# A change to a kernel

A Trainium2 kernel in raw Bass. Each change is traced through the code before it is run; then its result is given, and at the end why.

## The inputs

From the reference program:

~~~python
D_MODEL = 1024
BATCH = 1
SEQ = 256
DEPTH = 2
CHUNK = 64
WINDOW = 128
WIN_CHUNKS = WINDOW // CHUNK
WIN_KEYS = WIN_CHUNKS * CHUNK
ATTN_WIDTH = D_MODEL // 2
POOL_WIDTH = D_MODEL - ATTN_WIDTH
HEAD_DIM = 64
N_Q_HEADS = ATTN_WIDTH // HEAD_DIM
N_KV_HEADS = 2
Q_PER_KV = N_Q_HEADS // N_KV_HEADS
KV_WIDTH = N_KV_HEADS * HEAD_DIM
POOL_WINDOWS = (2, 4, 8, 16)
N_POOL_GROUPS = len(POOL_WINDOWS)
POOL_GROUP_WIDTH = POOL_WIDTH // N_POOL_GROUPS
IN_WIDTH = ATTN_WIDTH + 2 * KV_WIDTH + POOL_WIDTH
D_FF = 2816
N_EXPERTS = 8
TOP_K = 2
N_DENSE = (DEPTH + 1) // 2
N_MOE = DEPTH // 2
RMS_EPS = 1e-6
kernel_name = "hybrid_swa_sink_pool_moe_sandwich"
_drawn_inputs = setup_inputs
def setup_inputs(seed: int = 0) -> dict:
    key = jax.random.key(seed)
    ks = jax.random.split(key, 20)
    f = jnp.float32
    def nrm(k, shape, fan_in):
        return jax.random.normal(k, shape, f) * (fan_in ** -0.5)
    def gain(k, shape):
        return 1.0 + 0.1 * jax.random.normal(k, shape, f)
    return {
        "x": jax.random.normal(ks[0], (BATCH, SEQ, D_MODEL), f),
        "pre_mix_gain": gain(ks[1], (DEPTH, D_MODEL)),
        "w_in": nrm(ks[2], (DEPTH, D_MODEL, IN_WIDTH), D_MODEL),
        "attn_sinks": jax.random.normal(ks[3], (DEPTH, N_Q_HEADS), f),
        "pool_w": nrm(ks[4], (DEPTH, N_POOL_GROUPS, POOL_GROUP_WIDTH, POOL_GROUP_WIDTH), POOL_GROUP_WIDTH),
        "pool_scale": gain(ks[5], (DEPTH, POOL_WIDTH)),
        "attn_out_gain": gain(ks[6], (DEPTH, ATTN_WIDTH)),
        "pool_out_gain": gain(ks[7], (DEPTH, POOL_WIDTH)),
        "w_out": nrm(ks[8], (DEPTH, D_MODEL, D_MODEL), D_MODEL),
        "post_mix_gain": gain(ks[9], (DEPTH, D_MODEL)),
        "pre_ffn_gain": gain(ks[10], (DEPTH, D_MODEL)),
        "post_ffn_gain": gain(ks[11], (DEPTH, D_MODEL)),
        "dense_w_gate": nrm(ks[12], (N_DENSE, D_MODEL, D_FF), D_MODEL),
        "dense_w_up": nrm(ks[13], (N_DENSE, D_MODEL, D_FF), D_MODEL),
        "dense_w_down": nrm(ks[14], (N_DENSE, D_FF, D_MODEL), D_FF),
        "moe_router": nrm(ks[15], (N_MOE, D_MODEL, N_EXPERTS), D_MODEL),
        "moe_w_gate": nrm(ks[16], (N_MOE, N_EXPERTS, D_MODEL, D_FF), D_MODEL),
        "moe_w_up": nrm(ks[17], (N_MOE, N_EXPERTS, D_MODEL, D_FF), D_MODEL),
        "moe_w_down": nrm(ks[18], (N_MOE, N_EXPERTS, D_FF, D_MODEL), D_FF),
    }
def setup_inputs(seed=0):
    import zlib
    import numpy as np
    out = dict(_drawn_inputs(seed))
    spreads = {}
    factors = {}
    for name, (base, spread) in spreads.items():
        noise = np.random.default_rng([zlib.crc32(name.encode()), seed]).standard_normal(out[name].shape)
        drawn = base * np.exp(spread * noise) if base else spread * noise
        out[name] = __import__('jax').numpy.asarray(drawn.astype(out[name].dtype))
    for name, factor in factors.items():
        out[name] = (out[name] * factor).astype(out[name].dtype)
    return out
~~~

## The kernel

This version passes the check below. Parts that the changes do not touch are left out, as marked.

~~~python
from contextlib import ExitStack
import concourse.bass as bass
from concourse import mybir
F32 = mybir.dt.float32
F32R = mybir.dt.float32r
I32 = mybir.dt.int32
ACT = mybir.ActivationFunctionType
ALU = mybir.AluOpType
AX = mybir.AxisListType
P = 128
EPS = 1e-6
CHUNK = 64
# ... lines 13 to 16 left out
FAR = 2.0 ** 100
NOT_CHOSEN = -4096.0
PRE_MIX, POOL, ATTN, POST_MIX, PRE_FFN, POST_FFN = range(6)
T_MIX, T_OUT, T_FFN = range(3)
B_GU, B_TP, B_MISC, B_Y = 0, 2, 3, 4
B_HT, B_XG = 6, 7
# ... lines 23 to 29 stand in the diff
                post_mix_gain, pre_ffn_gain, post_ffn_gain, dense_w_gate, dense_w_up, dense_w_down, moe_router,
                moe_w_gate, moe_w_up, moe_w_down, out):
    _, S, D = x.shape
    DEPTH = w_in.shape[0]
    E, _, F = moe_w_gate.shape[1:]
    KT = D // P
    TT = S // P
    FC = 256
    NCH = F // FC
# ... lines 39 to 41 left out
    assert (S, D, TT, KT, DEPTH) == (256, 1024, 2, 8, 2) and NCH * FC == F and NCH % 2 == 1 and E % 2 == 0
    W_IN_USES, W_OUT_USES = 3, 2
    MIX_USES = W_IN_USES + W_OUT_USES
# ... lines 45 to 48 left out
    RAW = [(0, T_MIX, 0), (0, T_MIX, 1), (0, T_FFN, 0), (0, T_FFN, 1), (1, T_MIX, 0), (1, T_MIX, 1)]
    SCALED = [(0, T_OUT, 0), (0, T_OUT, 1), (1, T_OUT, 0), (1, T_OUT, 1), (1, T_FFN, 0), (1, T_FFN, 1)]
    GAIN_COLS = {(0, T_MIX): 0, (1, T_MIX): KT, (0, T_FFN): 2 * KT}
# ... lines 52 to 64 left out
    WIDE = 2 * FC
# ... lines 66 to 93 left out
    with ExitStack() as ctx:
        def sb(name, shape, dt=F32, at=ctx):
            return at.enter_context(nc.sbuf_tensor(name, shape, dt))
        def sem(name):
            return ctx.enter_context(nc.semaphore(name))
        lead = sb("lead", [P, 96])
        raw_gu = sb("raw_gu", [P, 2, KT, 2 * FC])
        raw_d = sb("raw_d", [P, 2, 2, D])
        hi_gu = sb("hi_gu", [P, 2, KT, 2 * FC], F32R)
        lo_gu = sb("lo_gu", [P, 2, KT, 2 * FC], F32R)
# ... lines 104 to 109 left out
        x_res = sb("x_res", [P, TT, D])
# ... lines 111 to 114 left out
        xt_hi = sb("xt_hi", [P, KT, S], F32R)
        xt_lo = sb("xt_lo", [P, KT, S], F32R)
        gains = [sb(f"gains{i}", [P, D]) for i in range(3)]
        pool_w_sb = sb("pool_w_sb", [P, NG, P])
        ident = sb("ident", [P, P])
# ... lines 120 to 128 left out
        gain_cols = sb("gain_cols", [P, 3 * KT])
# ... lines 130 to 203 left out
        before = sb("before", [P, P], F32R)
# ... lines 205 to 228 left out
        def down_split(hi_not_lo, q, r):
            if in_gate_up_slot(q, r):
                at = flat_piece(hi_gu if hi_not_lo else lo_gu, piece_slot(q, PIECES + r - (NCH - 2)))
# ... lines 232 to 238 left out
        flat_ht_lo = ht_lo[:].rearrange("p k s -> p (k s)")
        ps = ctx.enter_context(nc.psum_tensor("ps", [P, 8, 512], F32))
        def banks(b, n):
            return ps[:, b:b + n, :].rearrange("p b c -> p (b c)")
        x0_loaded = [sem(f"x0_loaded{n}") for n in range(2)]
        x1_loaded = sem("x1_loaded")
# ... lines 245 to 250 stand in the diff
        out_lo_half = sem("out_lo_half")
        mix_rows_loaded = sem("mix_rows_loaded")
        ffn_rows_loaded = sem("ffn_rows_loaded")
        gain_cols_turned = sem("gain_cols_turned")
        gain_cols_ready = sem("gain_cols_ready")
        zeros_warm = sem("zeros_warm")
        raw_turned = sem("raw_turned")
        raw_hi_done = sem("raw_hi_done")
        raw_lo_done = sem("raw_lo_done")
# ... lines 260 to 397 left out
        def piece(parity, h, columns=None):
            if columns is None:
                return (slice(None), parity, slice(h * KT // 2, (h + 1) * KT // 2))
            return (slice(None), parity, slice(None), slice(columns, columns + FC))
# ... lines 402 to 404 left out
        M_KV, M_U0, M_Q0, M_Q1, M_U1A, M_U1B, M_OUT0A, M_OUT0B, M_OUT1A, M_OUT1B = range(2 * MIX_USES)
        def mix_piece(l, m):
            slot, h = use_mix(l, m // 2) % 2, m % 2
            if m < M_U1A:
                return slot, h, (slice(None), slot, slice(None), slice(h * FC, (h + 1) * FC))
            if m < M_OUT0A:
                return slot, h, (slice(None), slot, slice(h * KT // 2, (h + 1) * KT // 2), slice(0, FC))
# ... lines 412 to 417 stand in the diff
        def out_half(l, half):
            slot, h, _ = mix_piece(l, M_OUT0B)
            return (slice(None), slot, slice(h * KT // 2 + 2 * half, h * KT // 2 + 2 * half + 2))
        block = ctx.enter_context(nc.Block())
        @block.sync
        def _(sp):
# ... lines 424 to 426 left out
            W_IN_COLUMNS = {M_KV: HALF, M_U0: HALF + 2 * P, M_Q0: 0, M_Q1: FC, M_U1A: HALF + 4 * P, M_U1B: HALF + 4 * P}
            def load_mix(l, m):
                slot, h, _ = mix_piece(l, m)
                base = 2 * use_mix(l, 0)
                if m in (M_KV, M_U0):
                    free = base - 2
                elif m in (M_Q0, M_Q1):
                    free = base
                elif m in (M_U1A, M_U1B):
                    free = mix_count(l, M_U0)
                elif m in (M_OUT0A, M_OUT0B):
# ... lines 438 to 443 left out
                if m < M_U1A:
                    to, c0, n = slice(h * FC, (h + 1) * FC), W_IN_COLUMNS[m], FC
                elif m < M_OUT0A:
                    to, c0, n = slice(0, FC), W_IN_COLUMNS[m], FC
# ... lines 448 to 450 left out
                if l == 0 and m in (M_KV, M_U0):
                    if m == M_U0:
                        sp.dma_start(raw_gu[:, slot, 0:KT // 2, to],
                                     w[0:KT // 2 * P, c0:c0 + n].rearrange("(k p) n -> p k n", p=P)
                                     ).then_inc(first_loaded[m], 16)
# ... lines 456 to 524 left out
            for n in range(2):
                cols = slice(n * HALF, (n + 1) * HALF)
                sp.dma_start(x_res[:, 0, cols], x[0, 0:P, cols]).then_inc(x0_loaded[n], 16)
            load_mix(0, M_KV)
            sp.dma_start(x_res[:, 1, :], x[0, P:2 * P, :]).then_inc(x1_loaded, 16)
# ... lines 530 to 569 left out
        def _(pool):
# ... lines 571 to 627 left out
            pool.memset(ident[:], 0.0).then_inc(const_made, 1)
# ... lines 629 to 702 left out
        def _(act):
            act.dma_start(gain_rows[:, 0, :], pre_mix_gain.rearrange("l (k p) -> (l k) p", p=P)).then_inc(mix_rows_loaded, 16)
            act.dma_start(raw_gu[:, mix_piece(0, M_KV)[0], 0:KT // 2, 0:FC],
                          w_in[0][0:KT // 2 * P, HALF:HALF + FC].rearrange("(k p) n -> p k n", p=P)
                          ).then_inc(first_loaded[M_KV], 16)
            act.dma_start(gain_rows[0:KT, 1, :], pre_ffn_gain[0:1, :].rearrange("l (k p) -> (l k) p", p=P)
                          ).then_inc(ffn_rows_loaded, 16)
            def split_gu(c, use, parity, h, level, columns=None):
# ... lines 711 to 713 left out
                act.copy(hi_gu[at], raw_gu[at]).then_inc(gu_hi_done, 1)
            def split_half(m, half):
                slot, h, _ = mix_piece(0, m)
                at = (slice(None), slot, slice(half * KT // 2, (half + 1) * KT // 2), slice(h * FC, (h + 1) * FC))
                if half == 0:
                    act.wait_ge(first_loaded[m], 16)
                    act.copy(hi_gu[at], raw_gu[at]).then_inc(first_hi, 1)
# ... lines 721 to 726 stand in the diff
                if m in (M_Q0, M_Q1) and l:
                    act.wait_ge(d_used, NCH)
                elif m in (M_U1A, M_U1B):
                    act.wait_ge(kv_mm, TT * (l + 1))
                elif m in (M_OUT0A, M_OUT0B):
                    act.wait_ge(q_mm, 2 * (l + 1))
                elif m in (M_OUT1A, M_OUT1B):
                    act.wait_ge(u_mm, 2 * TT * (l + 1))
                act.copy(hi_gu[at], raw_gu[at]).then_inc(gu_hi_done, 1)
            def split_q0(l):
                slot, h, _ = mix_piece(l, M_Q0)
# ... lines 738 to 740 left out
                act.copy(hi_gu[q_half(l, 0)], raw_gu[q_half(l, 0)]).then_inc(q_hi_half, 1)
                act.copy(hi_gu[q_half(l, 1)], raw_gu[q_half(l, 1)]).then_inc(gu_hi_done, 1)
            def split_out0b(l, half):
                slot, h, _ = mix_piece(l, M_OUT0B)
                act.wait_ge(gu_loaded[slot][h], 32 * (use_mix(l, M_OUT0B // 2) // 2 + 1))
                act.wait_ge(q_mm, 2 * (l + 1))
                act.copy(hi_gu[out_half(l, half)], raw_gu[out_half(l, half)]
                         ).then_inc(gu_hi_done if half else out_hi_half, 1)
            def split_first(l, j):
# ... lines 750 to 756 left out
                act.copy(hi_gu[at], raw_gu[at]).then_inc(gu_hi_done, 1)
# ... lines 758 to 763 left out
            def norm_by_halves(l, n, t, b, junk_rows=junk_squares, ready=lambda h: None):
# ... lines 765 to 773 left out
                act.activation(sum_sq[:, at], second, ACT.Identity, scale=1.0 / D, bias=eps[:, 0:1]).then_inc(sq_done, 1)
                act.wait_ge(sq_done, idx + 1)
                act.activation(root[:, at], first, ACT.Sqrt, scale=1.0 / D, bias=sum_sq[:, at]).then_inc(root_done, 1)
            def transposed(l, n, t):
                act.wait_ge(tr_done, tr_id(l, n, t) + 1)
                act.copy(xt_hi[:, :, t * P:(t + 1) * P],
                         banks(B_XT[n][t], 2).rearrange("p (k s) -> p k s", k=KT)).then_inc(xt_hi_done, 1)
            def raw_high(l, n, t, h):
                act.wait_ge(gain_cols_ready, 1 if (l, n) == (0, T_MIX) else 2)
                act.wait_ge(raw_turned, 2 * raw_id(l, n, t) + h + 1)
                for k in range(h * 4, h * 4 + 4):
                    at = GAIN_COLS[l, n] + k
                    last = act.activation(xt_hi[:, k, t * P:(t + 1) * P],
                                          ps[:, B_XT[n][t] + h, (k % 4) * P:(k % 4 + 1) * P], ACT.Copy,
                                          scale=gain_cols[:, at:at + 1])
                last.then_inc(raw_hi_done, 1)
# ... lines 790 to 793 left out
            def copy_kv(l, t):
                act.wait_ge(kv_mm, TT * l + t + 1)
                r = scale_of(norm_id(l, PRE_MIX, t))
                act.activation(k_rows[:, t, :, :, :], ps[:, B_KV[t], 0:P].rearrange("p (g a d) -> p g a d", g=2, a=1)
                               .broadcast_to([P, 2, 2, HEAD_DIM]), ACT.Copy, scale=r).then_inc(kv_copied, 1)
                act.activation(v_rows[:, t, :, 0:HEAD_DIM], ps[:, B_KV[t], P:2 * P].rearrange("p (g d) -> p g d", g=2),
                               ACT.Copy, scale=r).then_inc(kv_copied, 1)
# ... lines 801 to 809 left out
            def softmax(l, t):
                act.wait_ge(top_ready, TT * l + t + 1)
                for s in range(N_HEADS):
                    act.activation(probs[t][:, s, :], scores_at(t, s), ACT.Exp,
                                   bias=neg_top[:, t, s:s + 1], scale=HEAD_DIM ** -0.5).then_inc(exp_done, 1)
                act.wait_ge(gap_ready, TT * l + t + 1)
                act.activation(sink_exp[:, t, :], sink_gap[:, t, :], ACT.Exp).then_inc(sink_exp_done, 1)
            def copy_probs(l, t):
                act.wait_ge(probs_turned, TT * l + t + 1)
                act.copy(probs[t][:, 0:4, :], ps[:, B_SCORES[t], :].rearrange("p (h k) -> p h k", h=4)
# ... lines 820 to 827 left out
            def pre_mix(l, t):
                if l:
                    act.wait_ge(x_updated, TT * (2 * l - 1) + t + 1)
                elif t:
# ... lines 832 to 835 left out
                norm(norm_id(l, PRE_MIX, t), x_res[:, t, :], rows[:, t, :], D)
# ... lines 837 to 842 left out
            def pre_ffn(l, t):
                act.wait_ge(x_updated, TT * 2 * l + t + 1)
                norm(norm_id(l, PRE_FFN, t), x_res[:, t, :], rows[:, t, :], D)
            def post_ffn(t):
                act.wait_ge(*((ffn_tile0, 1) if t == 0 else (d_used, NCH)))
                norm_by_halves(0, POST_FFN, t, B_Y + 2 * t)
# ... lines 849 to 856 stand in the diff
                    raw_high(l, T_MIX, 1, 1)
                    split_half(M_U0, 0)
                    split_half(M_U0, 1)
                    split_q0(l)
                    pre_mix(l, 0)
                    pre_mix(l, 1)
                    split_mix(l, M_Q1)
                else:
                    post_ffn(0)
                    raw_high(l, T_MIX, 0, 0)
                    raw_high(l, T_MIX, 0, 1)
                    post_ffn(1)
                    split_q0(l)
                    raw_high(l, T_MIX, 1, 0)
                    raw_high(l, T_MIX, 1, 1)
# ... lines 872 to 879 left out
                act.copy(scale_rows[:], ps[:, B_SCALES, 0:S]).then_inc(scales_copied, 1)
                if l == 0:
                    act.copy(gain_cols[:, 2 * KT:3 * KT], ps[:, B_SCALES, S:S + KT]).then_inc(gain_cols_ready, 1)
                act.wait_ge(k_turned, l + 1)
                act.copy(k_t[:], ps[:, B_KT, :].rearrange("p (g s) -> p g s", g=2)).then_inc(k_copied, 1)
# ... lines 885 to 919 left out
                act.copy(router[:, :, 0, :], router_raw[:]).then_inc(router_hi_done, 1)
# ... lines 921 to 929 left out
            def first_silu(idx):
# ... lines 931 to 934 left out
                act.activation(silu[:, place, :], ps[:, FIRST_BANKS[idx], 0:FC], ACT.Silu,
                               scale=scale_of(norm_id(0, PRE_FFN, t))).then_inc(silu_done, 1)
            def network():
                def split_d(c, m):
# ... lines 939 to 942 left out
                    for k in range(2):
                        act.copy(hi_d[:, k, :], raw_d[:, c % 2, k, :]).then_inc(d_hi_done, 1)
                def turn(chunk, to=ht_hi):
                    act.wait_ge(h_turned, chunk + 1)
                    act.copy(to[:], ps[:, B_TP, :].rearrange("p (k s) -> p k s", k=2)).then_inc(ht_hi_done, 1)
# ... lines 948 to 956 left out
                def step(c, use, chunk, m=None):
# ... lines 958 to 965 left out
                    for t in range(TT):
# ... lines 967 to 973 left out
                        act.activation(silu[:, t, :], ps[:, B_GU + t, 0:FC], ACT.Silu,
                                       scale=scale_of(norm_id(0, PRE_FFN, t))).then_inc(silu_done, 1)
                def tail(chunk):
                    act.wait_ge(d_loaded[chunk % 2], 16 * (chunk // 2 + 1))
                    act.wait_ge(gu_used, NCH)
                    for k in range(2):
                        act.copy(last_down(hi_gu, k), raw_d[:, chunk % 2, k, :]).then_inc(d_hi_done, 1)
# ... lines 981 to 986 left out
            def split_piece(i, q, j):
# ... lines 988 to 994 left out
                act.copy(flat_piece(hi_gu, slot), flat_piece(raw_gu, slot)).then_inc(gu_hi_done, 1)
            def split_down(i, q, r, between=None):
# ... lines 997 to 1002 left out
                for k in range(2):
                    if k and between:
                        between()
                    act.copy(down_split(True, q, r)[:, k, :], raw_d[:, b, k, :]).then_inc(d_hi_done, 1)
            def hidden_hi(i, q, c):
# ... lines 1008 to 1010 left out
                act.copy(flat_ht_hi[:, 0:w], ps[:, B_HT, 0:w]).then_inc(ht_hi_done, 1)
# ... lines 1012 to 1024 left out
            def copy_y(i, q):
# ... lines 1026 to 1029 left out
                act.copy(y_sb[:], banks(B_Y, 2)).then_inc(y_copied, 1)
# ... lines 1031 to 1054 left out
            def experts():
# ... lines 1056 to 1060 left out
                act.copy(onehot_last[:], ps[:, B_TP, 0:S]).then_inc(last_copied, 1)
# ... lines 1062 to 1072 left out
                for r in range(2, NCH - 1):
# ... lines 1074 to 1079 left out
                    if r in (8, 9):
                        t = r - 8
                        act.wait_ge(early_summed, t + 1)
                        act.copy(early_hi[:, t, :], acc[:, t, :]).then_inc(early_hi_done, 1)
# ... lines 1084 to 1091 left out
                act.activation(half_of(xt_hi, 0)[:, 0:4, :], ps[:, B_Y, :].rearrange("p (k s) -> p k s", k=4), ACT.Copy,
                               scale=slot_gate[:, 0:1]).then_inc(last_hi_done, 1)
                act.wait_ge(d_used, down_of(0, q, NCH))
                act.activation(half_of(xt_hi, 0)[:, 4:8, :], ps[:, B_Y + 1, :].rearrange("p (k s) -> p k s", k=4), ACT.Copy,
                               scale=slot_gate[:, 0:1]).then_inc(last_hi_done, 1)
                return count
            def overflow_experts():
                act.wait_ge(last_lo_done, 2)
                act.copy(spare[:, 2:3], eps[:, 0:1]).then_inc(y_copied, 1)
                with act.Fori(0, E // 2) as i:
                    for q in (E, E + 1):
                        e = i * 2 + (q - E)
                        act.wait_ge(rows_picked, e + 1)
                        act.copy(picked[:], banks(B_HT, 2)).then_inc(picked_copied, 1)
# ... lines 1106 to 1117 left out
                        act.copy(y_sb[:], banks(B_Y, 2)).then_inc(y_copied, 1)
# ... lines 1119 to 1137 left out
        def _(pe):
# ... lines 1139 to 1142 left out
            def turn_rows(l, n, t):
                pe.wait_ge(rows_ready, tr_id(l, n, t) + 1)
                for k in range(KT):
                    last = pe.transpose(ps[:, B_XT[n][t] + k // 4, (k % 4) * P:(k % 4 + 1) * P],
                                        rows[:, t, k * P:(k + 1) * P], ident[:])
                last.then_inc(tr_done, 1)
            def warm(times):
                zeros = hi_gu[:, 1, KT - 1, :]
                for _ in range(times):
                    pe.matmul(ps[:, B_WARM, :], zeros[:, 0:P], zeros, start=True, stop=True)
            def turn_gains():
                pe.wait_ge(mix_rows_loaded, 16)
                pe.transpose(ps[:, B_GAIN_COLS, 0:2 * KT], gain_rows[:, 0, :], ident[0:2 * KT, 0:2 * KT]
                             ).then_inc(gain_cols_turned, 1)
            def turn_raw(l, n, t, between=None):
                first = (l, n) == (0, T_MIX)
                if not first:
                    pe.wait_ge(x_half_updated, raw_id(l, n, t) - 1)
                elif t:
                    pe.wait_ge(x1_loaded, 16)
                for k in range(KT):
                    if between and k == KT // 2:
                        between()
                    if not first and k == KT // 2:
# ... lines 1167 to 1174 stand in the diff
                pe.wait_ge(raw_lo_done, KT * raw_id(l, n, t) + k + 1)
            def spread_scales(l):
                if l == 0:
                    pe.wait_ge(ffn_rows_loaded, 16)
                    pe.transpose(ps[:, B_SCALES, S:S + KT], gain_rows[0:KT, 1, :], ident[0:KT, 0:KT])
                pe.wait_ge(rstd_done, norm_id(l, PRE_MIX, TT - 1) + 1)
                for t in range(TT):
                    r = rstd[:, norm_column(norm_id(l, PRE_MIX, t))]
                    last = pe.transpose(ps[:, B_SCALES, t * P:(t + 1) * P], r.broadcast_to([P, P]), ident[:])
                last.then_inc(scales_spread, 1)
            def tokens_times(l, slot, c0, t, o, ready):
                a = slice(t * P, (t + 1) * P)
                for k in range(KT):
                    ready(k)
                    last = mm3(o, xt_hi[:, k, a], xt_lo[:, k, a], hi_gu[:, slot, k, c0:c0 + FC],
                               lo_gu[:, slot, k, c0:c0 + FC], k == 0, k == KT - 1)
                return last
            def cols_times(slot, c0, o, ready=lambda k: None):
                for k in range(KT):
                    ready(k)
                    last = mm3(o, hi_gu[:, slot, k, c0:c0 + P], lo_gu[:, slot, k, c0:c0 + P], xt_hi[:, k, :],
# ... lines 1196 to 1202 stand in the diff
            def kv(l, t, between=None):
                def ready(k):
# ... lines 1205 to 1211 stand in the diff
                def ready(k):
                    if between and k == KT // 2:
                        between()
                    if (n, t) == (0, 0) and k % (KT // 2) == 0:
                        weights_ready(l, M_U0, k)
                slot = use_mix(l, 2 * n) % 2
                last = tokens_times(l, slot, (FC, 0)[n], t, ps[:, B_U[t], n * FC:(n + 1) * FC], ready)
                last.then_inc(u_mm, 1)
            def q(l, n):
                def ready(k):
                    if k == 0 and n == 0:
                        pe.wait_ge(q_lo_half, l + 1)
                    elif k % (KT // 2) == 0:
                        pe.wait_ge(gu_lo_done, mix_count(l, (M_Q0, M_Q1)[n]))
                for m in range(2):
                    last = cols_times(use_mix(l, 1) % 2, n * FC + m * P, ps[:, B_Q[n], m * S:(m + 1) * S], ready)
                last.then_inc(q_mm, 1)
            def turn_keys(l):
                pe.wait_ge(kv_copied, 2 * TT * (l + 1))
                for g in range(2):
                    for t in range(TT):
                        last = pe.transpose(in_order(ps[:, B_KT, g * S:(g + 1) * S], t),
                                            k_rows[:, t, g, :, :].rearrange("p a d -> p (a d)"), ident[:])
# ... lines 1235 to 1287 left out
            def out_products(l, t, n, after):
                slot = use_mix(l, W_IN_USES + n) % 2
                a = slice(t * P, (t + 1) * P)
                for k in range(KT):
                    if t == 0 and n == 0 and k == KT // 2:
                        pe.wait_ge(out_lo_half, l + 1)
                    elif t == 0 and n == 0 and k == KT - 2:
                        pe.wait_ge(gu_lo_done, mix_count(l, M_OUT0B))
                    elif t == 0 and k % (KT // 2) == 0:
                        pe.wait_ge(gu_lo_done, mix_count(l, M_OUT0A + 2 * n + k // (KT // 2)))
                    last = mm3(ps[:, B_OUT[t] + n, :], xt_hi[:, k, a], xt_lo[:, k, a], hi_gu[:, slot, k, :],
                               lo_gu[:, slot, k, :], k == 0, k == KT - 1)
                    if k == KT - 1:
                        if n == 1:
                            last.then_inc(out_mm, 1)
                        elif t == 1:
                            last.then_inc(w_out_used, 1)
                    if k in after:
                        after[k]()
            def xt_ready(l, n, t):
                pe.wait_ge(xt_lo_done, tr_id(l, n, t) + 1)
            def mixing(l):
# ... lines 1310 to 1316 stand in the diff
                    u(l, 0, 0)
                else:
                    kv(l, 0)
                    u(l, 0, 0, lambda: turn_raw(l, T_MIX, 1))
                    kv(l, 1)
                q(l, 0)
# ... lines 1323 to 1570 left out
            def scatter_last(t, n):
# ... lines 1572 to 1576 left out
                pe.matmul(o, picks, half_of(xt_lo, 0)[:, ks, :], start=False, stop=True).then_inc(last_scattered, 1)
# ... lines 1578 to 1698 left out
        def _(dve):
# ... lines 1700 to 1709 left out
            def split_mix(l, m):
                dve.wait_ge(gu_hi_done, mix_count(l, m))
                at = mix_piece(l, m)[2]
                dve.tensor_tensor(lo_gu[at], raw_gu[at], hi_gu[at].bitcast(F32), ALU.subtract
                                  ).then_inc(gu_lo_done, 1)
            def split_q0(l, half):
# ... lines 1716 to 1720 left out
                dve.tensor_tensor(lo_gu[at], raw_gu[at], hi_gu[at].bitcast(F32), ALU.subtract
                                  ).then_inc(gu_lo_done if half else q_lo_half, 1)
            def split_out0b(l, half):
# ... lines 1724 to 1728 left out
                dve.tensor_tensor(lo_gu[at], raw_gu[at], hi_gu[at].bitcast(F32), ALU.subtract
                                  ).then_inc(gu_lo_done if half else out_lo_half, 1)
            def split_half(m, half):
                slot, h, _ = mix_piece(0, m)
                at = (slice(None), slot, slice(half * KT // 2, (half + 1) * KT // 2), slice(h * FC, (h + 1) * FC))
                if half == 0:
                    dve.wait_ge(first_hi, m + 1)
                else:
                    dve.wait_ge(gu_hi_done, mix_count(0, m))
                dve.tensor_tensor(lo_gu[at], raw_gu[at], hi_gu[at].bitcast(F32), ALU.subtract
                                  ).then_inc(first_lo if half == 0 else gu_lo_done, 1)
            def raw_low(l, n, t, h):
                dve.wait_ge(raw_hi_done, 2 * raw_id(l, n, t) + h + 1)
                for k in range(h * 4, h * 4 + 4):
                    at = GAIN_COLS[l, n] + k
                    dve.scalar_tensor_tensor(xt_lo[:, k, t * P:(t + 1) * P],
# ... lines 1745 to 1750 stand in the diff
                dve.tensor_tensor(q_t[:, 2 * n:2 * n + 2, :], ps[:, B_Q[n], :].rearrange("p (m s) -> p m s", m=2),
                                  scale_rows[:].rearrange("p (a s) -> p a s", a=1).broadcast_to([P, 2, S]), ALU.mult
                                  ).then_inc(q_copied, 1)
            def split_first(l, j):
                if l:
                    split_piece(0, 0, j)
# ... lines 1757 to 1764 left out
            def low_part(l, tr, t):
                dve.wait_ge(xt_hi_done, tr_id(l, tr, t) + 1)
                dve.tensor_tensor(xt_lo[:, :, t * P:(t + 1) * P],
                                  banks(B_XT[tr][t], 2).rearrange("p (k s) -> p k s", k=KT),
                                  xt_hi[:, :, t * P:(t + 1) * P].bitcast(F32), ALU.subtract
                                  ).then_inc(xt_lo_done, 1)
            def pre_norm(l, n, t):
# ... lines 1772 to 1774 left out
                dve.scalar_tensor_tensor(rows[:, t, :], x_res[:, t, :], r, gains[s][:], ALU.mult, ALU.mult
                                         ).then_inc(rows_ready, 1)
            def weighted_halves(l, n, t, b, to=rows):
                s, fill = gain_of(l, n)
                dve.wait_ge(gain_loaded[s], gain_level(s, fill))
                for h in range(2):
# ... lines 1781 to 1783 left out
                    dve.tensor_tensor(to[:, t, cols], ps[:, b + h, :], gains[s][:, cols], ALU.mult).then_inc(vec_step, 1)
# ... lines 1785 to 1795 left out
            def post_norm(l, n, t, src):
# ... lines 1797 to 1800 left out
                dve.tensor_tensor(x_res[:, t, :], x_res[:, t, :], rows[:, t, :], ALU.add).then_inc(x_updated, 1)
# ... lines 1802 to 1815 left out
            def attention_max(l, t):
# ... lines 1817 to 1823 left out
                dve.tensor_scalar(neg_top[:, t, :], top[:, t, :], -1.0, None, ALU.mult).then_inc(top_ready, 1)
                dve.tensor_tensor(by(sink_gap), sink, by(top), ALU.subtract).then_inc(gap_ready, 1)
# ... lines 1826 to 1829 left out
            def attention_out(l, t):
# ... lines 1831 to 1836 left out
                dve.tensor_tensor(rows[:, t, 0:HALF].rearrange("p (m r d) -> p m r d", r=2, d=HEAD_DIM),
                                  mixed[:, :, :, 0:HEAD_DIM].rearrange("p r m d -> p m r d"),
                                  inv_denom[:, t, :].rearrange("p (r m a) -> p m r a", r=2, a=1)
                                  .broadcast_to([P, 4, 2, HEAD_DIM]), ALU.mult).then_inc(attn_scaled, 1)
# ... lines 1841 to 1844 left out
            def pool_out(l, t):
# ... lines 1846 to 1848 left out
                dve.tensor_tensor(rows[:, t, HALF:D], ps[:, B_POOL_OUT, :], gains[s][:, 0:HALF], ALU.mult
                                  ).then_inc(pool_scaled, 1)
            def head_norm(l, n, t):
# ... lines 1852 to 1854 left out
                r = scale_of(norm_id(l, n, t))
                ins = dve.scalar_tensor_tensor(rows[:, t, c0:c0 + HALF], rows[:, t, c0:c0 + HALF], r,
                                               gains[s][:, c0:c0 + HALF], ALU.mult, ALU.mult)
                if n == ATTN:
                    ins.then_inc(rows_ready, 1)
                else:
# ... lines 1861 to 1868 stand in the diff
                    raw_low(l, T_MIX, 1, 1)
                    split_half(M_U0, 0)
                    split_half(M_U0, 1)
                    split_q0(l, 0)
                    split_q0(l, 1)
                    make_bias(0)
# ... lines 1875 to 1879 left out
                else:
                    post_halves(0, POST_FFN, 0, B_Y)
                    raw_low(l, T_MIX, 0, 0)
                    raw_low(l, T_MIX, 0, 1)
                    post_halves(0, POST_FFN, 1, B_Y + 2)
                    split_q0(l, 0)
                    raw_low(l, T_MIX, 1, 0)
                    raw_low(l, T_MIX, 1, 1)
# ... lines 1888 to 1942 left out
            def first_hidden(idx):
                _, t, place = FIRST_HIDDEN[idx]
                dve.wait_ge(silu_done, idx + 1)
                dve.scalar_tensor_tensor(hidden[:, place, :], ps[:, FIRST_BANKS[idx], FC:2 * FC], ffn_scale(t),
                                         silu[:, place, :], ALU.mult, ALU.mult).then_inc(h_done, 1)
            def ffn_scale(t):
                return rstd[:, norm_column(norm_id(0, PRE_FFN, t))]
            def network():
                def split_d(c, chunk, between=None):
                    for k in range(2):
# ... lines 1953 to 1958 left out
                        dve.tensor_tensor(lo, raw_d[:, c % 2, k, :], hi.bitcast(F32), ALU.subtract).then_inc(d_lo_done, 1)
                def turn(chunk, hi=ht_hi, lo=ht_lo):
                    dve.wait_ge(ht_hi_done, chunk + 1)
                    dve.tensor_tensor(lo[:], ps[:, B_TP, :].rearrange("p (k s) -> p k s", k=2),
                                      hi[:].bitcast(F32), ALU.subtract).then_inc(ht_lo_done, 1)
# ... lines 1964 to 1972 left out
                def step(c, use, chunk, m=None):
# ... lines 1974 to 1978 left out
                    for t in range(TT):
                        dve.wait_ge(silu_done, hidden_id(chunk, t) + 1)
                        dve.scalar_tensor_tensor(hidden[:, t, :], ps[:, B_GU + t, FC:2 * FC], ffn_scale(t),
                                                 silu[:, t, :], ALU.mult, ALU.mult).then_inc(h_done, 1)
# ... lines 1983 to 2012 left out
            def find_slots():
                wide = lambda x: x[:].rearrange("p (t a) -> p t a", a=1).broadcast_to([P, TT, E])
                link(dve.tensor_reduce(best[:], logits[:], AX.X, ALU.max))
                dve.tensor_tensor(gap[:], logits[:], wide(best), ALU.subtract).then_inc(gap_to_best, 1)
# ... lines 2017 to 2038 left out
            def find_gates():
# ... lines 2040 to 2044 left out
                dve.tensor_tensor(gates[:], weight[:], wide(best), ALU.mult).then_inc(gates_ready, 1)
# ... lines 2046 to 2076 left out
            def split_piece(i, q, j):
# ... lines 2078 to 2080 left out
                dve.tensor_tensor(flat_piece(lo_gu, slot_at), flat_piece(raw_gu, slot_at),
                                  flat_piece(hi_gu, slot_at).bitcast(F32), ALU.subtract).then_inc(gu_lo_done, 1)
# ... lines 2083 to 2096 left out
            def hidden_of(i, q, c):
# ... lines 2098 to 2101 left out
                dve.tensor_tensor(flat_hidden[:, 0:w], flat_silu[:, 0:w], up, ALU.mult).then_inc(h_done, 1)
            def gathered_lo(i, q, part):
# ... lines 2104 to 2107 left out
                dve.tensor_tensor(half_of(xt_lo, q % 2)[:, ks, :], ps[:, b, :].rearrange("p (k s) -> p k s", k=4),
                                  half_of(xt_hi, q % 2)[:, ks, :].bitcast(F32), ALU.subtract).then_inc(xg_lo_done, 1)
# ... lines 2110 to 2136 left out
            def experts():
# ... lines 2138 to 2156 left out
                for r in range(2, NCH - 1):
                    period(0, q, r, True, True, last=True)
                    if r in (6, 7):
                        t = r - 6
                        dve.wait_ge(early_scaled, t + 1)
                        dve.scalar_tensor_tensor(acc[:, t, :], rows[:, t, :], back_gate[:, 0, t:t + 1], acc[:, t, :],
                                                 ALU.mult, ALU.add).then_inc(early_summed, 1)
# ... lines 2164 to 2172 left out
                for n in range(2):
                    ks = slice(n * 4, (n + 1) * 4)
                    dve.wait_ge(last_hi_done, n + 1)
                    dve.scalar_tensor_tensor(half_of(xt_lo, 0)[:, ks, :], ps[:, B_Y + n, :].rearrange("p (k s) -> p k s", k=4),
                                             slot_gate[:, 0:1], half_of(xt_hi, 0)[:, ks, :].bitcast(F32), ALU.mult,
                                             ALU.subtract).then_inc(last_lo_done, 1)
# ... lines 2179 to 2184 left out
            def finish(t):
                s, fill = gain_of(1, POST_FFN)
                dve.tensor_tensor(rows[:, t, :], acc[:, t, :], gains[s][:], ALU.mult).then_inc(gained, 1)
# ... lines 2188 to 2190 left out
            def overflow_experts():
# ... lines 2192 to 2195 left out
                with dve.Fori(0, E // 2) as i:
                    for q in (E, E + 1):
# ... lines 2198 to 2203 left out
                        dve.tensor_tensor(half_of(xt_lo, q % 2), banks(B_HT, 2).rearrange("p (k s) -> p k s", k=KT),
                                          half_of(xt_hi, q % 2).bitcast(F32), ALU.subtract).then_inc(over_lo_done, 1)
# ... lines 2206 to 2214 left out
                        for t in range(TT):
                            dve.wait_ge(scattered, e * TT + (t + 1))
                            dve.scalar_tensor_tensor(acc[:, t, :], banks(B_HT, 2), gates[:, t, bass.ds(e, 1)],
                                                     acc[:, t, :], ALU.mult, ALU.add).then_inc(expert_added, 1)
# ... lines 2219 to 2221 left out
            dve.memset(hi_gu[:, 1, KT - 1, :].bitcast(F32), 0.0).then_inc(zeros_warm, 1)
            dve.wait_ge(const_made, 4)
            dve.wait_ge(gain_cols_turned, 1)
            dve.tensor_copy(gain_cols[:, 0:2 * KT], ps[:, B_GAIN_COLS, 0:2 * KT]).then_inc(gain_cols_ready, 1)
            dve.wait_ge(gain_cols_ready, 1)
# ... lines 2227 to 2255 left out
~~~

## The check

Each version is built for the chip and then run in the instruction-level simulator with its race detector on. The run must end, and the outputs must be finite and agree with the reference within bounds. A version can fail by a data race, a semaphore race, a deadlock, NaN or inf, wrong values, a read of memory that it has not written, or a refusal by the build. The simulator fills memory that was never written with NaN and refuses most reads of bytes that still belong to an earlier tile. The race detector takes semaphore waits and drains, with what follows from them, as order. Queue order serves between TensorE's matmuls and transposes, except in the row-tile case below; on another engine it does not order a compute instruction's write after an earlier compute instruction's read, whatever the distance. It also counts as data races, when nothing orders them, two engines on one PSUM bank and 32-partition quadrant, reads included; two matmuls from different row tiles of one tiling mode into one bank and quadrant; and two Pool instructions in which different Q7 cores both read or both write the same 16 partitions, the cores being counted from each operand's start partition. A wait on an engine's compute instruction covers its earlier compute instructions. Most reads of SBUF or PSUM bytes last written under another tensor's name are refused, padding included.

## Change 1, to the kernel above

~~~diff
--- before.py
+++ after.py
@@ -23,7 +23,7 @@
 B_LOGITS, B_PLACES, B_COUNTS, B_ALL, B_XG0 = 4, 4, 7, ((0, 1), (5, 6)), (3, 7)
 B_XT = {T_MIX: (2, 4), T_OUT: (4, 6), T_FFN: (4, 6)}
 B_KV, B_U, B_Q, B_KT, B_POOLED, B_POOL_OUT = (0, 2), (1, 3), (4, 7), 6, (1, 0), 1
-B_WARM, B_GAIN_COLS, B_SCALES = 0, 7, 5
+B_WARM, B_PAIR, B_GAIN_COLS, B_SCALES = 0, 6, 7, 5
 B_SCORES, B_ATTN, B_OUT = (4, 6), (4, 2), (0, 2)
 AW = HEAD_DIM + 1
 def build_trunk(nc, x, pre_mix_gain, w_in, attn_sinks, pool_w, pool_scale, attn_out_gain, pool_out_gain, w_out,
@@ -245,6 +245,9 @@
         first_loaded = [sem(f"first_loaded{m}") for m in range(2)]
         first_hi = sem("first_hi")
         first_lo = sem("first_lo")
+        first_pair_hi = sem("first_pair_hi")
+        first_pair_lo = sem("first_pair_lo")
+        raw_pair_hi = sem("raw_pair_hi")
         q_hi_half = sem("q_hi_half")
         q_lo_half = sem("q_lo_half")
         out_hi_half = sem("out_hi_half")
@@ -412,6 +415,12 @@
             return slot, h, (slice(None), slot, slice(h * KT // 2, (h + 1) * KT // 2))
         def mix_count(l, m):
             return 2 * use_mix(l, 0) + m + 1
+        def first_pair(pair):
+            return (slice(None), mix_piece(0, M_KV)[0], slice(2 * pair, 2 * pair + 2), slice(0, FC))
+        def raw_place(l, n, t, k):
+            if (l, n, t) == (0, T_MIX, 0) and k in (2, 3):
+                return ps[:, B_PAIR, (k - 2) * P:(k - 1) * P]
+            return ps[:, B_XT[n][t] + k // 4, (k % 4) * P:(k % 4 + 1) * P]
         def q_half(l, half):
             slot, _, at = mix_piece(l, M_Q0)
             return (slice(None), slot, slice(half * KT // 2, (half + 1) * KT // 2), at[3])
@@ -721,6 +730,16 @@
                 else:
                     act.wait_ge(gu_loaded[slot][h], 32)
                     act.copy(hi_gu[at], raw_gu[at]).then_inc(gu_hi_done, 1)
+            def first_high(pair):
+                act.wait_ge(gain_cols_ready, 1)
+                act.wait_ge(raw_turned, 1)
+                for k in (2 * pair, 2 * pair + 1):
+                    last = act.activation(xt_hi[:, k, 0:P], raw_place(0, T_MIX, 0, k), ACT.Copy,
+                                          scale=gain_cols[:, k:k + 1])
+                last.then_inc(raw_hi_done if pair else raw_pair_hi, 1)
+            def split_pair(pair):
+                act.wait_ge(first_loaded[M_KV], 16)
+                act.copy(hi_gu[first_pair(pair)], raw_gu[first_pair(pair)]).then_inc(first_hi if pair else first_pair_hi, 1)
             def split_mix(l, m):
                 slot, h, at = mix_piece(l, m)
                 act.wait_ge(gu_loaded[slot][h], 32 * (use_mix(l, m // 2) // 2 + 1))
@@ -849,8 +868,9 @@
             def mixing(l):
                 if l == 0:
                     act.activation(spare[:, 1:2], eps[:, 0:1], ACT.Sqrt)
-                    split_half(M_KV, 0)
-                    raw_high(l, T_MIX, 0, 0)
+                    for pair in range(2):
+                        first_high(pair)
+                        split_pair(pair)
                     split_half(M_KV, 1)
                     raw_high(l, T_MIX, 0, 1)
                     raw_high(l, T_MIX, 1, 0)
@@ -1167,8 +1187,7 @@
                         pe.wait_ge(x_updated, TT * (2 * l - (n == T_MIX)) + t + 1)
                     if first and t == 0 and k % 4 == 0:
                         pe.wait_ge(x0_loaded[k // 4], 16)
-                    turned = pe.transpose(ps[:, B_XT[n][t] + k // 4, (k % 4) * P:(k % 4 + 1) * P],
-                                          x_res[:, t, k * P:(k + 1) * P], ident[:])
+                    turned = pe.transpose(raw_place(l, n, t, k), x_res[:, t, k * P:(k + 1) * P], ident[:])
                     if k % 4 == 3:
                         turned.then_inc(raw_turned, 1)
             def raw_ready(l, n, t, k):
@@ -1196,7 +1215,9 @@
                                xt_lo[:, k, :], k == 0, k == KT - 1)
                 return last
             def weights_ready(l, m, k):
-                if l == 0 and m in (M_KV, M_U0) and k < KT // 2:
+                if (l, m, k) == (0, M_KV, 0):
+                    pe.wait_ge(first_pair_lo, 1)
+                elif l == 0 and m in (M_KV, M_U0) and k < KT // 2:
                     pe.wait_ge(first_lo, m + 1)
                 else:
                     pe.wait_ge(gu_lo_done, mix_count(l, m))
@@ -1205,7 +1226,7 @@
                     if between and k == KT // 2:
                         between()
                     raw_ready(l, T_MIX, t, k)
-                    if t == 0 and k % (KT // 2) == 0:
+                    if t == 0 and (k % (KT // 2) == 0 or (l, k) == (0, 2)):
                         weights_ready(l, M_KV, k)
                 tokens_times(l, use_mix(l, 0) % 2, 0, t, ps[:, B_KV[t], 0:FC], ready).then_inc(kv_mm, 1)
             def u(l, n, t, between=None):
@@ -1310,7 +1331,8 @@
                 if l == 0:
                     pe.wait_ge(zeros_warm, 1)
                     warm(4)
-                    turn_raw(l, T_MIX, 0, turn_gains)
+                    turn_gains()
+                    turn_raw(l, T_MIX, 0)
                     warm(4)
                     kv(l, 0, lambda: turn_raw(l, T_MIX, 1))
                     kv(l, 1)
@@ -1745,6 +1767,16 @@
                                              ps[:, B_XT[n][t] + h, (k % 4) * P:(k % 4 + 1) * P], gain_cols[:, at:at + 1],
                                              xt_hi[:, k, t * P:(t + 1) * P].bitcast(F32), ALU.mult, ALU.subtract
                                              ).then_inc(raw_lo_done, 1)
+            def first_low(pair):
+                dve.wait_ge(*((raw_hi_done, 1) if pair else (raw_pair_hi, 1)))
+                for k in (2 * pair, 2 * pair + 1):
+                    dve.scalar_tensor_tensor(xt_lo[:, k, 0:P], raw_place(0, T_MIX, 0, k),
+                                             gain_cols[:, k:k + 1], xt_hi[:, k, 0:P].bitcast(F32), ALU.mult, ALU.subtract
+                                             ).then_inc(raw_lo_done, 1)
+            def split_pair(pair):
+                dve.wait_ge(*((first_hi, 1) if pair else (first_pair_hi, 1)))
+                dve.tensor_tensor(lo_gu[first_pair(pair)], raw_gu[first_pair(pair)], hi_gu[first_pair(pair)].bitcast(F32),
+                                  ALU.subtract).then_inc(first_lo if pair else first_pair_lo, 1)
             def copy_q(l, n):
                 dve.wait_ge(q_mm, 2 * l + n + 1)
                 dve.wait_ge(scales_copied, l + 1)
@@ -1861,8 +1893,9 @@
                     link(ins)
             def mixing(l):
                 if l == 0:
-                    split_half(M_KV, 0)
-                    raw_low(l, T_MIX, 0, 0)
+                    for pair in range(2):
+                        first_low(pair)
+                        split_pair(pair)
                     split_half(M_KV, 1)
                     raw_low(l, T_MIX, 0, 1)
                     raw_low(l, T_MIX, 1, 0)
~~~

### Trace

1. Hunks in order.
 - Constants: adds `B_PAIR = 6`.
 - Semaphores: adds `first_pair_hi`, `first_pair_lo`, `raw_pair_hi`.
 - Helpers: `first_pair(pair)` names two k rows of the first weight piece. `raw_place` sends k = 2, 3 of (0, T_MIX, 0) to bank 6.
 - ScalarE helpers: `first_high`, `split_pair`.
 - ScalarE `mixing(0)`: half 0 becomes two alternating pairs, rows first.
 - TensorE `turn_raw`: output goes through `raw_place`.
 - `weights_ready` and `kv`: a wait at k = 0 on `first_pair_lo`, and a new one at k = 2.
 - TensorE `mixing(0)`: `turn_gains()` moves from mid-`turn_raw` to before it.
 - VectorE helpers: `first_low`, `split_pair`.
 - VectorE `mixing(0)`: the same alternation.

2. Addresses of the weight pairs. `M_KV` is 0, so h = 0. The old half 0 covered k rows 0:4, columns 0:256 of its slot. `first_pair(0)` is rows 0:2 and `first_pair(1)` rows 2:4, both with `slice(0, FC)`. The union equals the old half, and `split_half(M_KV, 1)` still covers rows 4:8. Nothing is left unwritten.

3. Addresses of the transposed rows. For (0, T_MIX, 0), k = 0, 1 go to bank 2 columns 0:256. For k = 2 the place is bank 6 columns 0:128, and for k = 3 columns 128:256. For k = 4..7 it is bank 3. The ScalarE and VectorE readers use the same `raw_place`. Their h = 1 readers still use `B_XT[n][t] + h` = bank 3, which agrees. Token tile 1 and layer 1 fail the tuple test, so they keep the old places that `raw_high` and `raw_low` read.

4. Is a ScalarE read of the first rows covered? `turned.then_inc(raw_turned, 1)` fires at k = 3 and k = 7 as before. `first_high` waits `raw_turned` 1, which covers k = 0..3, since TensorE matmuls complete in program order. It also waits `gain_cols_ready` 1, met by the VectorE `tensor_copy`. Both operands are therefore ready.

5. Counts of the row semaphores. `first_high(0)` raises `raw_pair_hi` to 1 and `first_high(1)` raises `raw_hi_done` to 1. The next `raw_high(l, T_MIX, 0, 1)` makes it 2, and VectorE's h = 1 half waits for 2. `first_low` increments `raw_lo_done` once per k: 1, 2 for pair 0 and 3, 4 for pair 1. TensorE's `raw_ready` waits for k + 1 in the same order, so k = 2 waits for 3, and k = 7 for 8 after `raw_low`. The totals equal the old ones.

6. Counts of the weight semaphores. `split_pair(0)` raises `first_pair_hi`, and VectorE answers with `first_pair_lo`. Pair 1 raises `first_hi` to 1, then `first_lo` to 1. `split_half(M_U0, 0)` follows on both engines and makes each 2, matching `first_hi, m + 1` and `first_lo, m + 1` with m = 1. TensorE waits at k = 0 for `first_pair_lo` 1. At k = 2 it falls to `first_lo` 1, and at k = 4 to `gu_lo_done` `mix_count(0, 0)` = 1. Does k = 2 really reach a wait? `(l, k) == (0, 2)` with t = 0 admits it. Each new semaphore has one increment and one waiting engine, so no wait can be met by another increment.

7. Bank conflicts between ScalarE and VectorE. ScalarE reads bank 2 in `first_high(0)`; VectorE reads bank 2 only after `raw_pair_hi`. ScalarE may then be in `first_high(1)` while VectorE is still on bank 2, but that read is of bank 6. VectorE enters bank 6 only after `raw_hi_done` 1, by which time ScalarE has finished there and goes on to bank 3. Bank 3 is handed over by `raw_hi_done` 2. The Trainium skill makes any two engines in one bank and quadrant a collision, reads included; the separate bank meets that rule.

8. Bank conflicts with TensorE. It writes banks 2 and 6 before raising `raw_turned`, then bank 3, the warm-up bank 0, `kv` bank 0, and banks 4 and 5 for tile 1. `kv(0, 1)` writes bank 2 after `kv(0, 0)` passed `raw_lo_done` 8, so all VectorE reads are over, and by their waits ScalarE's too.

9. Is bank 6 reused too soon? The printed next writer is `turn_keys` through `B_KT`, after `kv_copied` 4. TensorE has already waited for `raw_lo_done` 4, which covers VectorE's bank 6 reads and, through `raw_hi_done`, ScalarE's. `B_SCORES[1]` and `T_OUT` tile 1 come later on the same TensorE queue. An early user of bank 6 in an unprinted startup line cannot be excluded, but none is printed.

10. The moved `turn_gains()`. It reads `gain_rows` behind `mix_rows_loaded` 16 and uses `ident`. Who orders `ident` against Pool's memset? The old code already ran `turn_raw`'s k = 0..3 transposes with `ident` before `turn_gains`, directly after `warm(4)`, and nothing in that stretch waits on Pool. So the ordering wait precedes `mixing`; its line is left out. Bank 7 has no other printed user this early.

11. Cycle check. VectorE starts with the zero memset, then waits `const_made` and `gain_cols_turned`. TensorE needs only `zeros_warm`, the gain rows and `ident` to raise the latter. ScalarE's first wait in `mixing(0)` is now `gain_cols_ready`, but its input DMAs were issued before it. TensorE then waits only for `x0_loaded`. ScalarE order is high 0, split 0, high 1, split 1; VectorE order is low 0, split 0, low 1, split 1. Each VectorE wait names a ScalarE step earlier in that list, and no ScalarE wait inside it needs VectorE after `gain_cols_ready`. There is no cycle.

12. Reuse of buffers. ScalarE's later overwrite of slot 1, which the warm matmuls read, stays behind the tile 1 `raw_high` waits on `raw_turned` 3 and above; TensorE raises those after both `warm(4)` calls. `raw_gu` pair reads on VectorE precede the `gu_lo_done` of the same piece, so a wait on that count covers them. `split_pair` reads `raw_gu` behind `first_loaded[M_KV]` 16.

13. Operand legality. `first_low` has one PSUM tensor, one `[P, 1]` scalar and one SBUF tensor, like `raw_low`. The transposes write 128 fp32 columns inside one bank. Three semaphores are added; the printed lines do not give the total.

14. Weighing. No fault was found. The riskiest new access is ScalarE reading k = 2, 3 while VectorE reads k = 0, 1; `return ps[:, B_PAIR, (k - 2) * P:(k - 1) * P]` closes it by splitting the banks. The next riskiest is the reuse of bank 6, closed by `raw_ready` in `kv`. The forecast is a pass, with small doubt for unprinted startup lines and the semaphore total.

Verdict before the run: it passes the check (chance of passing: 90 in 100).

### Result

The version passed the check. It also gave the right result on a Trainium2 chip.

## Why change 1 passed

A near version failed with a data race:

~~~text
PsumBankConflict: PSUM bank conflict (core 0): DVE READ(ps) and the earlier Activation READ(ps) both use PSUM bank 2, partitions 0-31, and nothing orders them: the earlier instruction is Activation instruction #9 and engine DVE is only synchronized with Activation instructions through #6.
Prior Instruction I-1820 : ACT Activation out=[dt.float32r@xt_hi_set+768:[[2048, 128], [1, 128]]] in=[dt.float32@ps_set+1408:[[4096, 128], [1, 128]], 0, dt.float32@gain_cols_set+3:[[24, 128], [1, 1]], 0] func=ActivationFunctionType.Copy  update:S[raw_hi_done]++1
[cut]
~~~

From that version to this one:

~~~diff
--- before.py
+++ after.py
@@ -24,5 +24,5 @@
 B_XT = {T_MIX: (2, 4), T_OUT: (4, 6), T_FFN: (4, 6)}
 B_KV, B_U, B_Q, B_KT, B_POOLED, B_POOL_OUT = (0, 2), (1, 3), (4, 7), 6, (1, 0), 1
-B_WARM, B_GAIN_COLS, B_SCALES = 0, 7, 5
+B_WARM, B_PAIR, B_GAIN_COLS, B_SCALES = 0, 6, 7, 5
 B_SCORES, B_ATTN, B_OUT = (4, 6), (4, 2), (0, 2)
 AW = HEAD_DIM + 1
@@ -418,4 +418,8 @@
         def first_pair(pair):
             return (slice(None), mix_piece(0, M_KV)[0], slice(2 * pair, 2 * pair + 2), slice(0, FC))
+        def raw_place(l, n, t, k):
+            if (l, n, t) == (0, T_MIX, 0) and k in (2, 3):
+                return ps[:, B_PAIR, (k - 2) * P:(k - 1) * P]
+            return ps[:, B_XT[n][t] + k // 4, (k % 4) * P:(k % 4 + 1) * P]
         def q_half(l, half):
             slot, _, at = mix_piece(l, M_Q0)
@@ -731,5 +735,5 @@
                 act.wait_ge(raw_turned, 1)
                 for k in (2 * pair, 2 * pair + 1):
-                    last = act.activation(xt_hi[:, k, 0:P], ps[:, B_XT[T_MIX][0], k * P:(k + 1) * P], ACT.Copy,
+                    last = act.activation(xt_hi[:, k, 0:P], raw_place(0, T_MIX, 0, k), ACT.Copy,
                                           scale=gain_cols[:, k:k + 1])
                 last.then_inc(raw_hi_done if pair else raw_pair_hi, 1)
@@ -1184,6 +1188,5 @@
                     if first and t == 0 and k % 4 == 0:
                         pe.wait_ge(x0_loaded[k // 4], 16)
-                    turned = pe.transpose(ps[:, B_XT[n][t] + k // 4, (k % 4) * P:(k % 4 + 1) * P],
-                                          x_res[:, t, k * P:(k + 1) * P], ident[:])
+                    turned = pe.transpose(raw_place(l, n, t, k), x_res[:, t, k * P:(k + 1) * P], ident[:])
                     if k % 4 == 3:
                         turned.then_inc(raw_turned, 1)
@@ -1768,5 +1771,5 @@
                 dve.wait_ge(*((raw_hi_done, 1) if pair else (raw_pair_hi, 1)))
                 for k in (2 * pair, 2 * pair + 1):
-                    dve.scalar_tensor_tensor(xt_lo[:, k, 0:P], ps[:, B_XT[T_MIX][0], k * P:(k + 1) * P],
+                    dve.scalar_tensor_tensor(xt_lo[:, k, 0:P], raw_place(0, T_MIX, 0, k),
                                              gain_cols[:, k:k + 1], xt_hi[:, k, 0:P].bitcast(F32), ALU.mult, ALU.subtract
                                              ).then_inc(raw_lo_done, 1)
~~~

The easiest place to break is the two-pair hand-over between ScalarE and VectorE. `first_low(0)` starts on `raw_pair_hi`, while ScalarE goes on to `split_pair(0)` and then `first_high(1)`, which reads k = 2 and 3. Nothing orders those reads against VectorE's.

`return ps[:, B_PAIR, (k - 2) * P:(k - 1) * P]` puts k = 2 and 3 in bank 6, so the overlapping reads use banks 2 and 6. Bank 6 passes to VectorE on `raw_hi_done` 1, and bank 3 on `raw_hi_done` 2.

The near version read `ps[:, B_XT[T_MIX][0], k * P:(k + 1) * P]` on both engines, so all four k lay in bank 2. The message names Activation instruction #9: offset 1408 is bank 2, column 384, with `gain_cols_set+3`, hence k = 3. VectorE was synchronized only through #6, likely k = 1, whose increment is `raw_pair_hi`. The VectorE instruction itself is cut; likely it is `first_low(0)`.

The deciding rule is in the check and the message: two engines on one PSUM bank and quadrant conflict, reads included. The Trainium skill's PSUM page states it for the chip too. The earlier kernel was safe because one increment per half handed over the whole bank.

The trace in hindsight. The forecast was right. Step 7 decided it, by asking which bank each engine reads while the other is still busy; the near version's message confirms that pairing. Several steps rest on lines left out: step 9 on no unprinted early user of bank 6, step 10 on a Pool wait before `mixing`, step 11 on the startup lines of ScalarE, and steps 6 and 12 on the value of `use_mix`. The pass settles for the check the doubts of steps 9, 10 and 13 about bank 6, `ident` and the semaphore total. On the chip, the stated run gave the right result; no chip run of the near version is shown.

To carry over. When one hand-over of a PSUM bank between ScalarE and VectorE is cut into smaller ones, check which bank the producer reads next while the consumer reads the part already released: disjoint columns do not help, a separate bank does.
